# A change to a kernel

A Trainium2 kernel in raw Bass for eight cores. Each change is traced through the code before it is run; then its result is given, and at the end why.

## The inputs

From the reference program:

~~~python
D_MODEL = 1024
BATCH = 1
SEQ = 1024
DEPTH = 1
FOURIER_GROUPS = 8
FOURIER_GROUP_DIM = 128
FOURIER_WIDTH = FOURIER_GROUPS * FOURIER_GROUP_DIM
ATTN_HEAD_DIM = 64
N_HEADS = D_MODEL // (2 * ATTN_HEAD_DIM)
QK_WIDTH = N_HEADS * 2 * ATTN_HEAD_DIM
V_WIDTH = N_HEADS * 2 * ATTN_HEAD_DIM
IN_WIDTH = FOURIER_WIDTH + 2 * QK_WIDTH + V_WIDTH
N_BRANCHES = 2
D_FF = ((-(-8 * D_MODEL // 3) + 255) // 256) * 256
PLE_DIM = 256
Q_BLOCK = 128
RMS_EPS = 1e-6
kernel_name = "hybrid_fnet_diffattn_encoder_block"
_drawn_inputs = setup_inputs
def setup_inputs(seed: int = 0) -> dict:
    key = jax.random.key(seed)
    ks = jax.random.split(key, 24)
    f32 = jnp.float32
    def w(k, shape, fan_in):
        return jax.random.normal(k, shape, f32) * (fan_in ** -0.5)
    def gain(k, shape):
        return 1.0 + 0.02 * jax.random.normal(k, shape, f32)
    L = DEPTH
    return {
        "x": jax.random.normal(ks[0], (BATCH, SEQ, D_MODEL), f32),
        "p": jax.random.normal(ks[1], (DEPTH, BATCH, SEQ, PLE_DIM), f32),
        "g_mix": gain(ks[2], (L, D_MODEL)),
        "w_in": w(ks[3], (L, D_MODEL, IN_WIDTH), D_MODEL),
        "lambda_q1": 0.1 * jax.random.normal(ks[4], (L, ATTN_HEAD_DIM), f32),
        "lambda_k1": 0.1 * jax.random.normal(ks[5], (L, ATTN_HEAD_DIM), f32),
        "lambda_q2": 0.1 * jax.random.normal(ks[6], (L, ATTN_HEAD_DIM), f32),
        "lambda_k2": 0.1 * jax.random.normal(ks[7], (L, ATTN_HEAD_DIM), f32),
        "g_subln": gain(ks[8], (L, 2 * ATTN_HEAD_DIM)),
        "w_fourier_out": w(ks[9], (L, FOURIER_WIDTH, D_MODEL), FOURIER_WIDTH),
        "w_attn_out": w(ks[10], (L, V_WIDTH, D_MODEL), V_WIDTH),
        "w_branch_gate": w(ks[11], (L, D_MODEL, N_BRANCHES * D_MODEL), D_MODEL),
        "b_branch_gate": 0.02 * jax.random.normal(ks[12], (L, N_BRANCHES * D_MODEL), f32),
        "w_o": w(ks[13], (L, D_MODEL, D_MODEL), D_MODEL),
        "g_ffn": gain(ks[14], (L, D_MODEL)),
        "w_ffn_gate": w(ks[15], (L, D_MODEL, D_FF), D_MODEL),
        "w_ffn_up": w(ks[16], (L, D_MODEL, D_FF), D_MODEL),
        "w_ffn_down": w(ks[17], (L, D_FF, D_MODEL), D_FF),
        "g_ple": gain(ks[18], (L, D_MODEL)),
        "w_ple_gate": w(ks[19], (L, D_MODEL, D_MODEL), D_MODEL),
        "w_ple_proj": w(ks[20], (L, PLE_DIM, D_MODEL), PLE_DIM),
        "g_final": gain(ks[21], (D_MODEL,)),
    }
def setup_inputs(seed=0):
    import zlib
    import numpy as np
    out = dict(_drawn_inputs(seed))
    spreads = {}
    factors = {'g_mix': 3.477,
     'lambda_k1': 4.497,
     'lambda_q2': 4.742,
     'g_subln': 6.993,
     'b_branch_gate': 8.0,
     'g_ffn': 4.655,
     'g_ple': 8.0,
     'g_final': 2.75}
    for name, (base, spread) in spreads.items():
        noise = np.random.default_rng([zlib.crc32(name.encode()), seed]).standard_normal(out[name].shape)
        drawn = base * np.exp(spread * noise) if base else spread * noise
        out[name] = __import__('jax').numpy.asarray(drawn.astype(out[name].dtype))
    for name, factor in factors.items():
        out[name] = (out[name] * factor).astype(out[name].dtype)
    return out
~~~

## The kernel

This version passes the check below. Parts that the changes do not touch are left out, as marked.

~~~python
from contextlib import ExitStack
import concourse.bass as bass
from concourse import mybir
F32 = mybir.dt.float32
F32R = mybir.dt.float32r
ALU = mybir.AluOpType
ACT = mybir.ActivationFunctionType
CORES = 8
P = 128
SEQ = 1024
D = 1024
KT = D // P
TT = SEQ // P
HALF = 512
MIRROR = P // 2
GROUPS = 8
HEADS = 8
HD = 64
PAIRS = HEADS // 2
D_FF = 2816
PLE = 256
EPS = 1e-6
LAMBDA_INIT = 0.8 - 0.6
NJ = -(-D_FF // HALF)
# ... lines 25 to 30 stand in the diff
    return [(name, per * q, per, c0, width) for q in range(KT // per)]
def row_chunks(name, first, count):
    return [(name, r, 1, 0, D) for r in range(first, first + count)]
# ... lines 34 to 50 left out
    elif kind in ("FG", "FU"):
        chunks = column_chunks({"FG": "w_ffn_gate", "FU": "w_ffn_up"}[kind], HALF * c, FF_WIDTH[c])
    elif kind in COLUMNS:
# ... lines 54 to 58 left out
    return chunks[n * s[2]:n * (s[2] + 1)]
COLUMNS = {"Q": ("w_in", D), "U": ("w_in", 0), "G": ("w_branch_gate", 0), "F": ("w_fourier_out", 0),
           "A": ("w_attn_out", 0), "O": ("w_o", 0), "PG": ("w_ple_gate", 0)}
# ... lines 62 to 90 stand in the diff
    for j in range(1, NJ):
        out += unit("FG", j) + [("gT", j - 1)] + unit("FU", j) + (unit("D", j - 1) if j < NJ - 1 else [("D", j - 1, 0)])
    out += [("gT", NJ - 1), ("D", NJ - 1, 0), ("D", NJ - 1, 1), ("x2T", 0), ("PP", 0, 0), ("x2T", 1), ("PP", 0, 1)]
    return out + [("PG", 0, 0), ("PG", 1, 0), ("PG", 0, 1), ("PG", 1, 1)]
SCHEDULE = schedule()
STEP = {s: i for i, s in enumerate(SCHEDULE)}
STREAM, USER = [], []
FIRST, COUNT = {}, {}
for _s in SCHEDULE:
    FIRST[_s], COUNT[_s] = len(STREAM), len(step_weights(_s))
    STREAM += step_weights(_s)
    USER += [_s] * COUNT[_s]
# ... lines 103 to 109 stand in the diff
TURN = {s: n for n, s in enumerate([("V", 0, 0), ("V", 0, 1)] + KEYS_OF_HALF[0] + KEYS_OF_HALF[1])}
TURN_BANK = dict(zip(TURN, (0, 1, 6, 2, 7, 3)))
for _s in SCHEDULE:
    if _s in TURN:
        continue
    _t = _s if _s[0] in "KV" else _s[:2]
    if _s[0] in "KV" or _s[0] in "QUGFO" and _s[2] == 0:
# ... lines 117 to 123 stand in the diff
ST_AT = {s: n for n, s in enumerate(s for s in SCHEDULE if s[0] in ("oT", "mT", "x1T", "pT", "gT", "x2T"))}
ST_BANK = {"oT": (2, 3), "mT": (2, 3), "x1T": (0, 1), "pT": (4,), "gT": (6, 7) * 3, "x2T": (6, 7)}
def used_up():
    done, count = {}, 0
    for s in SCHEDULE:
        if s[0] in ("K", "V", "PS"):
# ... lines 130 to 137 left out
def last_step(j):
    s = USER[j]
    if s[0] == "K":
        return (*s[:2], 1)
    if s[0] == "V":
        return (*s[:2], 3)
    if s[:2] == ("D", NJ - 1):
        return (*s[:2], 1)
    return s
def freed_by(j):
    s = USER[j]
    if s[0] == "K":
        return "k_done", 2 * s[1] + 2
    if s[0] == "V":
        return "v_done", 4 * s[1] + 4
    if s[0] == "PS":
        return "a_done", s[1] + 1 if s[1] < SUMS - 1 else SUMS + 1
# ... lines 155 to 172 stand in the diff
    return sum(RAW_HOME[i][0] == RAW_HOME[j][0] for i in RAW_HOME if i <= j)
def makes_until(s):
    here = STEP[s]
# ... lines 176 to 181 stand in the diff
    return min(makes_until(s), max([0] + [FIRST[a] + COUNT[a] for a in ahead if COUNT[a]]))
def tiles(ap):
    return ap.rearrange("p (f c) -> p f c", c=P)
def encoder_layer(nc, x, xt, p, stream, cols_in, consts_in, g_mix, b_branch_gate, g_ffn, g_ple, g_final,
                  chan_in, pos_in, distance_in, out):
    ctx = ExitStack()
    with ctx:
# ... lines 189 to 191 left out
        def place(name, at, shape, dt=F32):
            size = 4
            for n in shape[1:]:
                size *= n
            assert at % 32 == 0 and at + size <= arena_bytes, (name, at, size)
            return nc.alloc_sbuf_tensor_at(name, shape, dt, offset=base + at)
        def sem(name):
            return ctx.enter_context(nc.semaphore(name))
# ... lines 200 to 208 stand in the diff
        x_tiles = [place(f"x_tile{t}", x_home[t] * K, [P, D]) for t in range(TT)]
        xs_of = [HALVES] + list(range(HALVES))
        xs_lo = [place(f"xs_lo{c}", x_home[t] * K, [P, D], F32R) for c, t in enumerate(xs_of)]
        x_squares = [place(f"x_squares{r}", (128 + 4 * r) * K, [P, D]) for r in range(4)]
        pos_raw = place("pos_raw", 192 * K, [P, SUMS, P])
        pos_lo = place("pos_lo", 192 * K, [P, SUMS, P], F32R)
# ... lines 215 to 239 left out
        wt_hi = place("wt_hi", 168 * K, [P, TT, P], F32R)
        wt_lo = place("wt_lo", 172 * K, [P, TT, P], F32R)
        distance = place("distance", 176 * K, [P, SEQ])
# ... lines 243 to 248 stand in the diff
        o_part = place("o_part", 205 * K, [P, P])
        o_sum = place("o_sum", 205 * K + 512, [P, P])
        used = [206 * K + 256]
# ... lines 252 to 254 left out
        x_mean, x_rstd, x_sign = column("x_mean", TT), column("x_rstd", TT), column("x_sign", HALVES)
        x_ratio, slots, slot_part = column("x_ratio", HALVES), column("slots", 2 * GROUPS), column("slot_part", GROUPS)
        cols = column("cols", KT + HEADS + HALVES + 2)
        gain_col, q_scale = cols[:, 0:KT], cols[:, KT:KT + HEADS]
# ... lines 259 to 299 left out
        def bank(i, lo=0, hi=HALF):
            return banks[:, i, lo:hi]
        def half(n):
            return slice(n * HALF, (n + 1) * HALF)
        own = (slice(0, HD), slice(HD, P))
        x_in = [sem(f"x_in{t}") for t in range(TT)]
        xt_in = [sem(f"xt_in{k}") for k in range(KT)]
        gain_in, col_in, consts_ld, pos_ld = sem("gain_in"), sem("col_in"), sem("consts_ld"), sem("pos_ld")
        distance_ld, chan_ld, late_in = sem("distance_ld"), sem("chan_ld"), sem("late_in")
# ... lines 309 to 314 stand in the diff
        x_roots, x_sqd, x_signs, x_ratios, combed = sem("x_roots"), sem("x_sqd"), sem("x_signs"), sem("x_ratios"), sem("combed")
        pos_hid, pos_lod = sem("pos_hid"), sem("pos_lod")
        a_done, a_copied = sem("a_done"), sem("a_copied")
        k_done, v_done, turn_read = sem("k_done"), sem("v_done"), sem("turn_read")
        k_scaleds, k_his, k_los, v_his = sem("k_scaleds"), sem("k_his"), sem("k_los"), sem("v_his")
        q_tp, q_his, q_los = sem("q_tp"), sem("q_his"), sem("q_los")
        lam_dots, lam_exped, lam_ready, sub_ready = sem("lam_dots"), sem("lam_exped"), sem("lam_ready"), sem("sub_ready")
        score_done, biased, max_ready, exped = sem("score_done"), sem("biased"), sem("max_ready"), sem("exped")
        inv_done, coef_done, diff_done = sem("inv_done"), sem("coef_done"), sem("diff_done")
        t_done, t_his, t_los = sem("t_done"), sem("t_his"), sem("t_los")
        pv_done, o_parted, o_summed = sem("pv_done"), sem("o_parted"), sem("o_summed")
        o_sq, o_inv, o_done = sem("o_sq"), sem("o_inv"), sem("o_done")
        at_done, at_hid, at_lod = sem("at_done"), sem("at_hid"), sem("at_lod")
        chan_hid, chan_lod, ut_done = sem("chan_hid"), sem("chan_lod"), sem("ut_done")
        ut_hid, ut_lod, slot_step = sem("ut_hid"), sem("ut_lod"), sem("slot_step")
        slot_done, slot_hid, slot_lod = sem("slot_done"), sem("slot_hid"), sem("slot_lod")
        ch_done, ft_hid, ft_lod = sem("ch_done"), sem("ft_hid"), sem("ft_lod")
        st_done, st_his, st_los = sem("st_done"), sem("st_his"), sem("st_los")
        sig_done, gated, m_done, xg_done = sem("sig_done"), sem("gated"), sem("m_done"), sem("xg_done")
        x_added, r_sq, r_summed, r_inv = sem("x_added"), sem("r_sq"), sem("r_summed"), sem("r_inv")
        silu_done, gu_done, d_half = sem("silu_done"), sem("gu_done"), sem("d_half")
# ... lines 336 to 339 left out
        def ge(eng, s, value):
            if value > 0:
                eng.wait_ge(s, value)
# ... lines 343 to 353 left out
        gates = (gate_f, gate_a)
# ... lines 355 to 362 left out
        def st_dst(s):
            kind, n = s
            part = slice(4 * n, 4 * n + 4)
# ... lines 366 to 376 left out
        def st_bank(s):
            return bank(ST_BANK[s[0]][s[1]], 0, P * st_width(s))
        @block.sync
        def _(sp):
            def load_chunk(j):
                at, _, event = RAW_HOME[j]
                if event:
# ... lines 384 to 390 stand in the diff
                sp.dma_start(gain_ffn[:], g_ffn).then_inc(late_in, 16)
                sp.dma_start(p_raw[:], p).then_inc(late_in, 16)
                sp.dma_start(gain_ple[:], g_ple).then_inc(late_in, 16)
                sp.dma_start(gain_final[:], g_final).then_inc(late_in, 16)
            def load_channels():
                sp.wait_ge(a_done, SUMS + 1)
                sp.dma_start(chan_raw[:], chan_in).then_inc(chan_ld, 16)
            def load_distance():
                sp.wait_ge(a_copied, 2)
# ... lines 400 to 412 stand in the diff
            for t in X_ORDER:
                if t != HALVES:
                    sp.wait_ge(n_lo, (x_home[t] - 144) // 4 + 1)
                sp.dma_start(x_tiles[t][:], x[t]).then_inc(x_in[t], 16)
                if t == HALVES:
# ... lines 418 to 428 stand in the diff
                sp.dma_start(out[:, half(n)], y[:, half(n)]).then_inc(out_stored, 16)
            sp.wait_ge(out_stored, 32)
        @block.gpsimd
        def _(pool):
# ... lines 433 to 443 left out
            for n, t in enumerate(X_ORDER):
                pool.wait_ge(x_sqd if t in SQUARES_DVE else x_sq, SQ_AT[t] + 1)
# ... lines 446 to 477 left out
        def _(act):
            made = [0]
            def chunk_hi(j):
                at, _, event = HI_HOME[j]
                if event:
                    act.wait_ge(signal[event[0]], event[1])
                if USER[j] == ("PS", 0):
                    act.wait_ge(x_in[HALVES], 16)
                    nc.scalar.copy(w_hi_buf[at][:], x_tiles[HALVES][:]).then_inc(w_hi, 1)
                elif USER[j][0] == "PS":
                    c = USER[j][1]
                    act.wait_ge(combed, c)
                    nc.scalar.copy(w_hi_buf[at][:], x_tiles[c - 1][:]).then_inc(w_hi, 1)
                else:
                    act.wait_ge(raw_in[RAW_HOME[j][0]], 16 * loads(j))
                    nc.scalar.copy(w_hi_buf[at][:], w_raw[RAW_HOME[j][0]][:]).then_inc(w_hi, 1)
            def his_until(n):
                for j in range(made[0], n):
                    chunk_hi(j)
                made[0] = max(made[0], n)
            def square(src, dst, mean, done, width=D):
# ... lines 499 to 507 stand in the diff
                act.wait_ge(x_inv, X_ORDER.index(t) + 1)
                nc.scalar.activation(pos_hi[:, c, :], pos_raw[:, c, :], ACT.Copy, scale=x_rstd[:, t:t + 1])\
                    .then_inc(pos_hid, 1)
            def values_hi(s):
# ... lines 512 to 515 left out
                for i in range(2):
                    t = 2 * s[2] + i
                    ins = nc.scalar.activation(v2[:, t, 0, :], turn_bank(s)[:, 2 * P * i:2 * P * (i + 1)],
                                               ACT.Copy, scale=x_rstd[:, t:t + 1])
                ins.then_inc(v_his, 1)
            def turned_hi(k):
                act.wait_ge(xt_in[k], 16)
                nc.scalar.activation(h_hi[:, :, k, :], xt_tiles[k][:].rearrange("p (t n) -> p t n", n=P), ACT.Copy,
                                     scale=gain_col[:, k:k + 1]).then_inc(n_hi, 1)
            def keys_hi(s):
# ... lines 526 to 544 stand in the diff
            his_until(7)
# ... lines 546 to 551 stand in the diff
            position_hi(4)
            for s in SCHEDULE:
                kind, c = s[:2]
                if kind == "K" and c >= 2:
                    keys_hi(s)
# ... lines 557 to 563 stand in the diff
                    heads = slice(4 * c, 4 * c + 4)
                    nc.scalar.copy(q_hi[:, heads, :], tiles(bank(4 + c))).then_inc(q_his, 1)
                elif kind == "V" and s != ("V", 0, 0):
                    values_hi(s)
                elif kind == "S":
                    for i in range(2):
                        col = slice(2 * c + i, 2 * c + i + 1)
                        act.wait_ge(max_ready, 2 * c + i + 1)
                        nc.scalar.activation(probs[i][:], probs[i][:], ACT.Exp, bias=neg_max[:, col],
                                             scale=2.0 ** -(c + 1), accum_out=exp_sum[:, col]).then_inc(exped, 1)
                elif kind == "T":
                    act.wait_ge(t_done, T_AT[s] + 1)
                    ge(act, pv_done, c)
                    nc.scalar.copy(wt_hi[:, 4 * s[2]:4 * s[2] + 4, :], tiles(bank(4))).then_inc(t_his, 1)
                elif kind == "PV":
                    act.wait_ge(pv_done, c + 1)
                    ge(act, o_done, c)
                    nc.scalar.copy(o_part[:], bank(5, P, 2 * P)).then_inc(o_parted, 1)
# ... lines 582 to 587 left out
                elif kind == "UT":
                    act.wait_ge(ut_done, c + 1)
                    waves = tiles(bank(2 + c))
                    part = slice(4 * c, 4 * c + 4)
# ... lines 592 to 605 left out
                if s in GATES:
                    act.wait_ge(turn_read, TURN["G", GATES[s]] + 1)
                    gate = gates[GATES[s] // 2][:, half(GATES[s] % 2)]
# ... lines 609 to 641 left out
        def _(dve):
            made = [0]
            def lo_part(dst, src, hi):
                return nc.vector.tensor_tensor(dst, src, hi.bitcast(F32), ALU.subtract)
            def chunk_lo(j):
                hi = w_hi_buf[HI_HOME[j][0]][:]
                dve.wait_ge(w_hi, j + 1)
                if USER[j] == ("PS", 0):
                    lo_part(xs_lo[0][:], x_tiles[HALVES][:], hi).then_inc(w_lo, 1)
                elif USER[j][0] == "PS":
                    c = USER[j][1]
                    lo_part(xs_lo[c][:], x_tiles[c - 1][:], hi).then_inc(w_lo, 1)
                else:
                    at = RAW_HOME[j][0]
                    lo_part(w_lo_buf[at][:], w_raw[at][:], hi).then_inc(w_lo, 1)
            def los_until(n):
                for j in range(made[0], n):
                    chunk_lo(j)
                made[0] = max(made[0], n)
            def comb(t):
                dve.wait_ge(x_ratios, t + 1)
                if t in SQUARES_DVE:
                    dve.wait_ge(x_sqd, SQ_AT[t] + 1)
                nc.vector.scalar_tensor_tensor(x_tiles[t][:], x_tiles[HALVES + t][:], x_ratio[:, t:t + 1], x_tiles[t][:],
# ... lines 666 to 672 stand in the diff
                dve.wait_ge(pos_hid, c + 1)
                nc.vector.scalar_tensor_tensor(pos_lo[:, c, :], pos_raw[:, c, :], x_rstd[:, t:t + 1],
                                               pos_hi[:, c, :].bitcast(F32), ALU.mult, ALU.subtract).then_inc(pos_lod, 1)
            def values_lo(s):
                dve.wait_ge(v_his, 4 * s[1] + s[2] + 1)
                for i in range(2):
                    t = 2 * s[2] + i
                    ins = nc.vector.scalar_tensor_tensor(
                        v2[:, t, 1, :], turn_bank(s)[:, 2 * P * i:2 * P * (i + 1)], x_rstd[:, t:t + 1],
                        v2[:, t, 0, :].bitcast(F32), ALU.mult, ALU.subtract)
                ins.then_inc(turn_read, 1)
            def turned_lo(k):
                dve.wait_ge(n_hi, k + 1)
                nc.vector.scalar_tensor_tensor(h_lo[:, :, k, :], xt_tiles[k][:].rearrange("p (t n) -> p t n", n=P),
                                               gain_col[:, k:k + 1], h_hi[:, :, k, :].bitcast(F32),
                                               ALU.mult, ALU.subtract).then_inc(n_lo, 1)
            def keys_scaled(s):
                c, part = s[1], half(s[2])
# ... lines 691 to 693 left out
            def keys_lo(s):
                c, part = s[1], half(s[2])
                dve.wait_ge(k_his, K_AT[s] + 1)
                lo_part(k_lo[c % 2][:, part], k_scaled[c % 2][:, part], k_hi[c % 2][:, part]).then_inc(k_los, 1)
            def queries(c):
                dve.wait_ge(chunk_done, USED["Q", c, 1])
                nc.vector.scalar_tensor_tensor(
                    tiles(q_nat[:, half(c)]), tiles(turn_bank(("Q", c))), x_rstd[:, 0:1],
                    q_scale[:, 4 * c:4 * c + 4].unsqueeze(2).broadcast_to([P, 4, P]), ALU.mult, ALU.mult)\
                    .then_inc(turn_read, 1)
            def query_los(c):
# ... lines 705 to 716 stand in the diff
                nc.vector.tensor_tensor_reduce(lam_rows[2 * r], lam_rows[2 * r], lam_rows[2 * r + 1], 1.0, 0.0,
                                               ALU.mult, ALU.add, lam_dot[:, r:r + 1]).then_inc(lam_dots, 1)
# ... lines 719 to 736 stand in the diff
                sum0, sum1 = exp_sum[:, 2 * h:2 * h + 1], exp_sum[:, 2 * h + 1:2 * h + 2]
                col = slice(h, h + 1)
                dve.wait_ge(exped, 2 * h + 2)
# ... lines 740 to 757 left out
            def slot_lows():
                dve.wait_ge(slot_hid, 2)
                dve.wait_ge(ut_lod, 4)
                for lo, hi, part in ((cos_lo[:, :, 1, 0:1], cos_hi[:, :, 1, 0:1], slots[:, 0:GROUPS]),
                                     (sin_lo[:, :, 0:1], sin_hi[:, :, 0:1], slots[:, GROUPS:])):
                    lo_part(lo, part.unsqueeze(2), hi).then_inc(slot_lod, 1)
            for s in SCHEDULE:
                kind, c = s[:2]
                if kind == "K" and c >= 2:
                    keys_scaled(s)
                elif kind == "RT":
# ... lines 769 to 791 stand in the diff
                elif kind == "S":
                    if c == 0:
                        dve.wait_ge(distance_ld, 16)
                        dve.wait_ge(lam_ready, 1)
                    for i in range(2):
                        col = slice(2 * c + i, 2 * c + i + 1)
                        dve.wait_ge(score_done, 2 * c + i + 1)
# ... lines 799 to 806 left out
                elif kind == "T":
                    dve.wait_ge(t_his, T_AT[s] + 1)
                    part = (slice(None), slice(4 * s[2], 4 * s[2] + 4), slice(None))
                    lo_part(wt_lo[part], tiles(bank(4)), wt_hi[part]).then_inc(t_los, 1)
                elif kind == "AT":
                    dve.wait_ge(at_hid, c + 1)
                    part = (slice(None), slice(4 * c, 4 * c + 4), slice(None))
                    lo_part(at_lo[part], tiles(bank(c)), at_hi[part]).then_inc(at_lod, 1)
                elif kind == "OS":
                    dve.wait_ge(o_parted, c + 1)
                    nc.vector.tensor_tensor(o_sum[:], bank(5, 0, P), o_part[:], ALU.add).then_inc(o_summed, 1)
# ... lines 818 to 822 left out
                elif kind == "G" and s[2] == 1:
                    dve.wait_ge(*product_done(s))
                    dve.wait_ge(bias_in[c // 2], 16)
                    gate = gates[c // 2][:, half(c % 2)]
                    nc.vector.scalar_tensor_tensor(gate, turn_bank(("G", c)), x_rstd[:, 0:1], gate,
                                                   ALU.mult, ALU.add).then_inc(turn_read, 1)
                elif kind == "U" and s[2] == 1:
                    dve.wait_ge(*product_done(s))
                    nc.vector.tensor_copy(u_nat[:, half(c)], turn_bank(("U", c))).then_inc(turn_read, 1)
                elif kind == "UT":
                    waves = tiles(bank(2 + c))
                    part = slice(4 * c, 4 * c + 4)
                    dve.wait_ge(ut_hid, 2 * c + 2)
                    lo_part(cos_lo[:, part, :, :], waves[:, :, 0:MIRROR].unsqueeze(2).broadcast_to([P, 4, 2, MIRROR]),
                            cos_hi[:, part, :, :]).then_inc(ut_lod, 1)
# ... lines 838 to 843 stand in the diff
                        part = (slice(None), slice(4 * n, 4 * n + 4), slice(None))
                        lo_part(ft_lo[part], tiles(bank(n)), ft_hi[part]).then_inc(ft_lod, 1)
                elif kind == "F" and s[2] == 1:
                    dve.wait_ge(*product_done(s))
                    dve.wait_ge(sig_done, c + 1)
                    nc.vector.tensor_tensor(gated_f[:, half(c)], turn_bank(("F", c)), gate_f[:, half(c)], ALU.mult)\
                        .then_inc(turn_read, 1)
                elif s in MERGES:
                    n = MERGES[s]
                    dve.wait_ge(*product_done(("A", n, 3)))
                    dve.wait_ge(sig_done, 3 + n)
                    nc.vector.tensor_tensor(gated_a[:, half(n)], bank(n), gate_a[:, half(n)], ALU.mult).then_inc(gated, 1)
                    dve.wait_ge(gated, n + 1)
                    dve.wait_ge(turn_read, TURN["F", n] + 1)
# ... lines 858 to 903 left out
        def _(pe):
            def passes(out_ap, a_hi, a_lo, b_hi, b_lo, first, last):
                for q, (a, b) in enumerate(((a_hi, b_hi), (a_hi, b_lo), (a_lo, b_hi))):
                    ins = nc.tensor.matmul(out_ap, a, b, start=first and q == 0, stop=last and q == 2)
# ... lines 908 to 913 left out
            def columns(s, out_ap, a_hi, a_lo, width=HALF):
                per = CHUNK // width
                for q in range(COUNT[s]):
                    hi, lo = chunk(FIRST[s] + q, width)
                    for i in range(per):
                        k = per * (COUNT[s] * s[2] + q) + i
                        ins = passes(out_ap, a_hi[:, k, :], a_lo[:, k, :], hi[:, i, :], lo[:, i, :],
                                     k == 0, k == KT - 1)
                    ins.then_inc(chunk_done, 1)
            def transposes(out_bank, src, n, done):
                for f in range(n):
                    ins = nc.tensor.transpose(bank(out_bank, f * P, (f + 1) * P), src[:, f * P:(f + 1) * P], ident)
                ins.then_inc(done, 1)
# ... lines 927 to 930 left out
            def keys(s):
# ... lines 932 to 934 left out
                for k in range(KT):
                    ins = passes(tiles(turn_bank(s)), hi[:, k, :], lo[:, k, :], h_hi[:, toks, k, :],
                                 h_lo[:, toks, k, :], k == 0, k == KT - 1)
                ins.then_inc(k_done, 1)
            def first_keys():
                weights = [[b[:].rearrange("p (k n) -> p k n", n=P) for b in
# ... lines 941 to 954 stand in the diff
                            if k == KT - 1 and rows is h_lo:
                                ins.then_inc(k_done, 1)
            def position_sums(t):
                pe.wait_ge(pos_lod, t + 1)
                hi, lo = chunk(FIRST["PS", t], D)
                for n in range(2):
                    ins = passes(bank(4 + n), pos_hi[:, t, :], pos_lo[:, t, :], hi[:, 0, half(n)], lo[:, 0, half(n)],
                                 t == 0, t == SUMS - 1)
                    if t == SUMS - 1 or n == 1:
                        ins.then_inc(a_done, 1)
            def rstd_turns(n):
                pe.wait_ge(consts_ld, 16)
                pe.wait_ge(x_inv, TT)
                pe.wait_ge(turn_read, n + 1)
                for t in range(4 * n, 4 * n + 4):
# ... lines 970 to 975 stand in the diff
                if s in FIRST_KEYS:
                    continue
                if turn_of(s) is not None:
# ... lines 979 to 985 left out
                elif kind == "V":
                    parts = [chunk(FIRST[kind, c, 0] + q, 2 * P) for q in range(2)]
                    for i in range(2):
                        t = 2 * s[2] + i
                        for k in range(KT):
                            hi, lo = parts[k // 4]
                            ins = passes(turn_bank(s)[:, 2 * P * i:2 * P * (i + 1)], h_hi[:, t, k, :],
                                         h_lo[:, t, k, :], hi[:, k % 4, :], lo[:, k % 4, :], k == 0, k == KT - 1)
                    ins.then_inc(v_done, 1)
# ... lines 995 to 1012 left out
                elif kind == "CH":
                    pe.wait_ge(slot_lod, 2)
                    pe.wait_ge(chan_lod, 1)
                    for n in range(2):
# ... lines 1017 to 1020 left out
                        for side in range(2):
                            ins = passes(sums[:, :, side * MIRROR:(side + 1) * MIRROR], chan_hi[:, 1 + side, :],
# ... lines 1023 to 1027 left out
                elif kind == "S":
# ... lines 1029 to 1035 left out
                    for n in range(2):
                        for m, (q, part) in enumerate(((q_hi, 0), (q_hi, 1), (q_lo, 0))):
                            for i, rows in enumerate(own):
                                ins = nc.tensor.matmul(bank(2 * i + n), q[rows, c, :], keys_of[part][rows, half(n)],
# ... lines 1040 to 1102 left out
                elif kind == "D":
# ... lines 1104 to 1108 left out
                    for i in range(n_rows):
# ... lines 1110 to 1112 left out
                        for n in (s[2],) if last else range(2):
                            ins = passes(bank(4 + n),
# ... lines 1115 to 1120 left out
                elif kind == "PP":
# ... lines 1122 to 1125 left out
                    for n in range(2):
                        ins = passes(bank(n), pt_hi[:, k, :], pt_lo[:, k, :], hi[:, 0, half(n)], lo[:, 0, half(n)],
# ... lines 1128 to 1167 left out
def kernel(**inputs):
# ... lines 1169 to 1172 left out
    stream = _np.empty((len(STREAM_AT), P, CHUNK), _np.float32)
    for j, at in STREAM_AT.items():
        name, k, n, c0, width = STREAM[j]
        part = _np.asarray(inputs[name])[0, k * P:(k + n) * P, c0:c0 + width]
        stream[at] = part.reshape(n, P, width).transpose(1, 0, 2).reshape(P, CHUNK)
    x, p = _np.asarray(inputs["x"])[0], _np.asarray(inputs["p"])[0, 0]
    def rows(a):
# ... lines 1180 to 1185 stand in the diff
    for c in range(CORES):
        fixed = shape_constants(c)
        cols = _np.concatenate([g_cols, fixed["q_scale"], fixed["sign"], fixed["paired"], 1 - fixed["paired"]], 1)
        consts = _np.concatenate([fixed["ident"], rows(inputs["g_subln"]), *lams], 1)
        maps.append({"in_x_dram": _np.ascontiguousarray(x[token_order(c)].reshape(TT, P, D)),
# ... lines 1191 to 1204 left out
~~~

## The check

Each version is built for the chip and then run in the instruction-level simulator with its race detector on. The run must end, and the outputs must be finite and agree with the reference within bounds. A version can fail by a data race, a semaphore race, a deadlock, NaN or inf, wrong values, a read of memory that it has not written, or a refusal by the build. The simulator fills memory that was never written with NaN and refuses most reads of bytes that still belong to an earlier tile.

## Change 1, to the kernel above

~~~diff
--- before.py
+++ after.py
@@ -25,6 +25,8 @@
 FF_WIDTH = [min(HALF, D_FF - HALF * j) for j in range(NJ)]
 CHUNK = 1024
 HI_SLOTS = 6
+NEAR = 3
+IDLE_TURNS = 18
 RAW_SLOTS = 10
 def column_chunks(name, c0, width=HALF):
     per = CHUNK // width
@@ -62,29 +64,29 @@
 FIRST_KEYS = [("K", c, n) for c in range(2) for n in range(2)]
 HALVES = TT // 2
 SUMS = HALVES + 1
-SQUARES_DVE = (HALVES - 2, HALVES - 1)
+SQUARES_DVE = (HALVES - 2,)
 X_ORDER = [t for n in range(HALVES) for t in (HALVES + n, n)]
 def schedule():
     def unit(kind, c):
         return [(kind, c, n) for n in range(parts(kind))]
-    out = FIRST_KEYS + [("V", 0, 0), ("V", 0, 1), ("PS", 0), ("PS", 1), ("PS", 2), ("RT", 0), ("PS", 3), ("RT", 1), ("PS", 4)]
-    out += [("Q", 0, 0), ("AT", 0), ("Q", 0, 1), ("AT", 1)] + unit("U", 0) + unit("Q", 1) + [("QT", 0)]
-    out += unit("U", 1) + [("QT", 1), ("UT", 0)] + unit("G", 0) + [("UT", 1), ("V", 0, 2)] + unit("G", 1)
-    out += [("CH", 0), ("V", 0, 3), ("S", 0)] + unit("F", 0) + unit("F", 1)
+    out = FIRST_KEYS + [("V", 0, 0), ("V", 0, 1), ("PS", 0), ("PS", 1), ("RT", 0), ("PS", 2), ("RT", 1), ("PS", 3), ("PS", 4)]
+    out += [("Q", 0, 0), ("AT", 0), ("Q", 0, 1), ("AT", 1), ("Q", 1, 0)] + unit("U", 0) + [("Q", 1, 1), ("QT", 0)]
+    out += [("U", 1, 0), ("QT", 1), ("U", 1, 1), ("G", 0, 0), ("UT", 0), ("G", 0, 1), ("UT", 1)] + unit("G", 1)
+    out += [("CH", 0), ("V", 0, 2)] + unit("F", 0) + [("S", 0), ("V", 0, 3)] + unit("F", 1)
     for p in range(PAIRS):
         a, b = 2 * p, 2 * p + 1
         if p == 0:
-            out += [("T", a, 0), ("S", b), ("T", a, 1)] + unit("G", 2)
+            out += [("T", a, 0), ("S", b), ("G", 2, 0), ("T", a, 1), ("G", 2, 1)]
         else:
-            out += [("V", p, 0), ("T", a, 0), ("S", b), ("T", a, 1), ("V", p, 1), ("V", p, 2)]
+            out += [("V", p, 0), ("T", a, 0), ("S", b), ("V", p, 1), ("T", a, 1), ("V", p, 2)]
         if p < PAIRS - 1:
             out += [("V", p, 3)] if p else []
             out += [("K", a + 2, 0), ("PV", a), ("T", b, 0), ("OS", a), ("K", a + 2, 1), ("ON", a), ("T", b, 1),
                     ("K", b + 2, 0), ("S", a + 2), ("PV", b), ("OS", b), ("K", b + 2, 1), ("ON", b)]
         else:
-            out += [("oT", 0), ("V", p, 3), ("A", 0, 0), ("PV", a), ("T", b, 0), ("OS", a), ("A", 0, 1), ("ON", a),
-                    ("T", b, 1), ("A", 1, 0), ("PV", b), ("OS", b), ("G", 3, 0), ("ON", b)]
-    out += [("oT", 1), ("A", 1, 1), ("A", 0, 2), ("A", 0, 3), ("G", 3, 1), ("mT", 0), ("A", 1, 2), ("A", 1, 3)]
+            out += [("oT", 0), ("V", p, 3), ("A", 0, 0), ("A", 0, 1), ("PV", a), ("T", b, 0), ("OS", a), ("G", 3, 0),
+                    ("ON", a), ("T", b, 1), ("A", 1, 0), ("PV", b), ("OS", b), ("G", 3, 1), ("ON", b)]
+    out += [("oT", 1), ("A", 1, 1), ("A", 0, 2), ("A", 0, 3), ("A", 1, 2), ("mT", 0), ("A", 1, 3)]
     out += [("O", 0, 0), ("O", 0, 1), ("mT", 1), ("O", 1, 0), ("O", 1, 1), ("O", 0, 2), ("O", 0, 3), ("O", 1, 2)]
     out += [("x1T", 0), ("O", 1, 3), ("pT", 0)]
     out += [("FG", 0, 0), ("x1T", 1), ("FU", 0, 0), ("FG", 0, 1), ("FU", 0, 1)]
@@ -103,7 +105,7 @@
 N_CHUNKS = len(STREAM)
 STREAM_AT = {j: n for n, j in enumerate(j for j in range(N_CHUNKS) if STREAM[j][0] != "x")}
 MERGES = {("A", 0, 3): 0, ("A", 1, 3): 1}
-MAKES_CHUNKS = {_s: _after[0][-1] != "T" and _after[0] not in ("CH", "OS", "ON")
+MAKES_CHUNKS = {_s: (_after[0][-1] != "T" or _after[0] == "RT") and _after[0] not in ("CH", "OS", "ON")
                 and _after not in MERGES and _second not in MERGES
                 for _s, _after, _second in zip(SCHEDULE, SCHEDULE[1:] + [("end",)], SCHEDULE[2:] + [("end",)] * 2)}
 KEYS_OF_HALF = [[("K", c, n) for c in range(2)] for n in range(2)]
@@ -117,7 +119,7 @@
         TURN[_t] = len(TURN)
         TURN_BANK[_t] = 6 + TURN[_t] % 2
 TURN_FREE = {t: max([0] + [TURN[o] + 1 for o in TURN if TURN[o] < TURN[t] and TURN_BANK[o] == TURN_BANK[t]]) for t in TURN}
-GATES = {("G", 1, 0): 0, ("V", 0, 3): 1, ("A", 1, 1): 2, ("G", 3, 1): 3}
+GATES = {("G", 1, 0): 0, ("V", 0, 2): 1, ("V", PAIRS - 1, 3): 2, ("A", 0, 2): 3}
 T_AT = {s: n for n, s in enumerate(s for s in SCHEDULE if s[0] == "T")}
 K_AT = {s: n for n, s in enumerate(s for s in TURN if s[0] == "K")}
 SQ_AT = {t: n for on in (False, True) for n, t in enumerate(t for t in X_ORDER if (t in SQUARES_DVE) == on)}
@@ -155,18 +157,19 @@
     last = last_step(j)
     return "chunk_done", USED[last] - (FIRST[s] + COUNT[s] - 1 - j)
 def homes(pool, chunks):
-    free = {at: (-1 if step is None else STEP[step], event) for at, step, event in pool}
+    free = {at: (-1 if step is None else STEP[step], event) for at, step, event, _ in pool}
+    until = {at: len(SCHEDULE) if step is None else STEP[step] for at, _, _, step in pool}
     out = {}
     for j in chunks:
-        at = min(free, key=lambda a: free[a][0])
+        at = min((a for a in free if STEP[last_step(j)] < until[a]), key=lambda a: free[a][0])
         out[j] = (at, *free[at])
         free[at] = (STEP[last_step(j)], freed_by(j))
     return out
 LAST_S, LAST_V = ("S", HEADS - 1), ("V", PAIRS - 1, 3)
-HI_POOL = [(64 + 4 * r, None, None) for r in range(HI_SLOTS)]
-RAW_POOL = [(88 + 4 * r, None, None) for r in range(RAW_SLOTS)]
-RAW_POOL += [(at, LAST_S, ("score_done", 2 * HEADS)) for at in (184, 188)]
-RAW_POOL += [(at, LAST_V, ("v_done", 4 * PAIRS)) for at in (8, 12, 16, 20)]
+HI_POOL = [(64 + 4 * r, None, None, None) for r in range(HI_SLOTS)] + [(184, None, None, ("QT", 0))]
+RAW_POOL = [(88 + 4 * r, None, None, None) for r in range(RAW_SLOTS)]
+RAW_POOL += [(at, LAST_S, ("score_done", 2 * HEADS), None) for at in (184, 188)]
+RAW_POOL += [(at, LAST_V, ("v_done", 4 * PAIRS), None) for at in (8, 12, 16, 20)]
 HI_HOME = homes(HI_POOL, range(N_CHUNKS))
 RAW_HOME = homes(RAW_POOL, [j for j in range(N_CHUNKS) if USER[j][0] != "PS"])
 def loads(j):
@@ -176,6 +179,9 @@
     n = 0
     while n < N_CHUNKS and HI_HOME[n][1] <= here:
         n += 1
+    if STEP["oT", 0] <= here < STEP["x1T", 1]:
+        after = next(FIRST[a] for a in SCHEDULE[here + 1:] if COUNT[a])
+        n = min(n, after + NEAR)
     return n
 def needed_until(s):
     ahead = SCHEDULE[STEP[s] + 1:STEP[s] + 2]
@@ -200,9 +206,9 @@
         K = 1024
         h_hi = place("h_hi", 0, [P, TT, KT, P], F32R)
         h_lo = place("h_lo", 32 * K, [P, TT, KT, P], F32R)
-        w_hi_buf = {at: place(f"w_hi{at}", at * K, [P, CHUNK], F32R) for at, _, _ in HI_POOL}
-        w_raw = {at: place(f"w_raw{at}", at * K, [P, CHUNK]) for at, _, _ in RAW_POOL}
-        w_lo_buf = {at: place(f"w_lo{at}", at * K, [P, CHUNK], F32R) for at, _, _ in RAW_POOL}
+        w_hi_buf = {at: place(f"w_hi{at}", at * K, [P, CHUNK], F32R) for at, *_ in HI_POOL}
+        w_raw = {at: place(f"w_raw{at}", at * K, [P, CHUNK]) for at, *_ in RAW_POOL}
+        w_lo_buf = {at: place(f"w_lo{at}", at * K, [P, CHUNK], F32R) for at, *_ in RAW_POOL}
         xt_tiles = [place(f"xt_tile{k}", (144 + 4 * k) * K, [P, SEQ]) for k in range(KT)]
         x_home = {HALVES: 180, **{t: 160 + 4 * t for t in range(HALVES)},
                   **{HALVES + t: 144 + 4 * t for t in range(1, HALVES)}}
@@ -243,6 +249,7 @@
         q_hi = place("q_hi", 180 * K, [P, HEADS, P], F32R)
         q_lo = place("q_lo", 184 * K, [P, HEADS, P], F32R)
         o_nat = place("o_nat", 200 * K, [P, D])
+        zeros = place("zeros", 200 * K, [P, HALF], F32R)
         consts = place("consts", 204 * K, [P, 2 * P + 4 * HD])
         ident, sub_gain = consts[:, 0:P], consts[:, P:2 * P]
         lam_rows = [consts[:, 2 * P + HD * r:2 * P + HD * (r + 1)] for r in range(4)]
@@ -309,6 +316,9 @@
         bias_in = [sem(f"bias_in{n}") for n in range(2)]
         raw_in = {at: sem(f"raw_in{at}") for at in w_raw}
         w_hi, w_lo, chunk_done = sem("w_hi"), sem("w_lo"), sem("chunk_done")
+        zeros_set, early_hi, early_lo = sem("zeros_set"), sem("early_hi"), sem("early_lo")
+        keys_in = [[sem(f"keys_in{c}_{n}") for n in range(2)] for c in range(2)]
+        x0_in = [sem(f"x0_in{n}") for n in range(2)]
         x_sq, x_inv = sem("x_sq"), sem("x_inv")
         pool_ready, shift_done = sem("pool_ready"), sem("shift_done")
         n_hi, n_lo, rstd_turned, rstd_ready = sem("n_hi"), sem("n_lo"), sem("rstd_turned"), sem("rstd_ready")
@@ -384,7 +394,7 @@
                     sp.wait_ge(signal[event[0]], event[1])
                 sp.dma_start(w_raw[at][:], stream[STREAM_AT[j]]).then_inc(raw_in[at], 16)
             def load_bias(n, gate):
-                sp.dma_start(gate[:], b_branch_gate[:, n * D:(n + 1) * D]).then_inc(bias_in[n], 16)
+                sp.dma_start(gate[:], b_branch_gate[n]).then_inc(bias_in[n], 16)
             def load_late():
                 sp.wait_ge(score_done, 2 * HEADS)
                 sp.dma_start(x_own[:], x[0]).then_inc(late_in, 16)
@@ -400,13 +410,19 @@
                 sp.wait_ge(q_tp, 2)
                 sp.dma_start(distance[:], distance_in).then_inc(distance_ld, 16)
                 load_bias(1, gate_a)
+            def load_keys(c, n):
+                sp.dma_start(w_raw[RAW_HOME[c][0]][:, half(n)], stream[STREAM_AT[c]][:, half(n)]).then_inc(keys_in[c][n], 16)
             sp.dma_start(cols[:], cols_in).then_inc(col_in, 16)
-            keys0, keys1, values = FIRST["K", 0, 0], FIRST["K", 1, 0], FIRST["V", 0, 0]
-            load_chunk(keys0)
-            for k in range(KT):
+            values = FIRST["V", 0, 0]
+            load_keys(0, 0)
+            for n in range(2):
+                sp.dma_start(xt_tiles[0][:, half(n)], xt[0][:, half(n)]).then_inc(x0_in[n], 16)
+            load_keys(1, 0)
+            for k in range(1, KT):
                 sp.dma_start(xt_tiles[k][:], xt[k]).then_inc(xt_in[k], 16)
-                if k == 0:
-                    load_chunk(keys1)
+                if k == 1:
+                    load_keys(0, 1)
+                    load_keys(1, 1)
             load_chunk(values)
             load_chunk(values + 1)
             sp.dma_start(pos_raw[:], pos_in).then_inc(pos_ld, 16)
@@ -418,11 +434,12 @@
                     sp.dma_start(consts[:], consts_in).then_inc(consts_ld, 16)
             sp.dma_start(gain_mix[:], g_mix).then_inc(gain_in, 16)
             early = [(STEP["PS", SUMS - 1], load_channels), (STEP["QT", 1], load_distance), (STEP[LAST_S], load_late)]
-            for n, j in enumerate(sorted(set(RAW_HOME) - {keys0, keys1, values, values + 1})):
+            for n, j in enumerate(sorted(set(RAW_HOME) - {0, 1, values, values + 1})):
                 while early and RAW_HOME[j][1] >= early[0][0]:
                     early.pop(0)[1]()
                 load_chunk(j)
-                if n == 5:
+                if n == 9:
+                    sp.wait_ge(k_done, 4)
                     load_bias(0, gate_f)
             for n in range(2):
                 sp.wait_ge(y_done[n], 1)
@@ -499,9 +516,9 @@
                 nc.scalar.activation(dst, src, ACT.Square, scale=width ** -0.5, accum_out=mean).then_inc(done, 1)
             def square_x(t):
                 n = SQ_AT[t]
-                ge(act, x_sq, n - 3)
+                ge(act, x_sq, n - 2)
                 act.wait_ge(x_in[t], 16)
-                square(x_tiles[t][:], x_squares[n % 4][:], x_mean[:, t:t + 1], x_sq)
+                square(x_tiles[t][:], x_squares[n % 3][:], x_mean[:, t:t + 1], x_sq)
             def position_hi(c):
                 t = xs_of[c]
                 act.wait_ge(pos_ld, 16)
@@ -526,19 +543,30 @@
                 c, part = s[1], half(s[2])
                 act.wait_ge(turn_read, TURN[s] + 1)
                 nc.scalar.copy(k_hi[c % 2][:, part], k_scaled[c % 2][:, part]).then_inc(k_his, 1)
-            his_until(1)
+            def early_keys_hi(c, n):
+                act.wait_ge(keys_in[c][n], 16)
+                ins = nc.scalar.copy(w_hi_buf[HI_HOME[c][0]][:, half(n)], w_raw[RAW_HOME[c][0]][:, half(n)])
+                ins.then_inc(w_hi if n else early_hi, 1)
+            early_keys_hi(0, 0)
             act.wait_ge(col_in, 16)
-            for k in range(KT):
+            for n in range(2):
+                act.wait_ge(x0_in[n], 16)
+                nc.scalar.activation(h_hi[:, 4 * n:4 * n + 4, 0, :], xt_tiles[0][:, half(n)].rearrange("p (t n) -> p t n", n=P),
+                                     ACT.Copy, scale=gain_col[:, 0:1]).then_inc(early_hi if n == 0 else n_hi, 1)
+            early_keys_hi(1, 0)
+            turned_hi(1)
+            early_keys_hi(0, 1)
+            early_keys_hi(1, 1)
+            made[0] = 2
+            for k in range(2, KT):
                 turned_hi(k)
-                if k == 0:
-                    his_until(2)
             his_until(4)
             square_x(4)
             his_until(5)
             square_x(0)
             square_x(5)
+            square_x(1)
             position_hi(0)
-            square_x(1)
             his_until(6)
             position_hi(1)
             square_x(6)
@@ -546,6 +574,7 @@
             position_hi(2)
             square_x(7)
             values_hi(("V", 0, 0))
+            square_x(3)
             his_until(8)
             position_hi(3)
             his_until(9)
@@ -557,7 +586,8 @@
                 elif kind == "RT":
                     act.wait_ge(rstd_turned, c + 1)
                     nc.scalar.copy(rstd_row[:, half(c)], bank(c)).then_inc(rstd_ready, 1)
-                    for keys in KEYS_OF_HALF[c]:
+                elif s == ("Q", 0, 1):
+                    for keys in KEYS_OF_HALF[0] + KEYS_OF_HALF[1]:
                         keys_hi(keys)
                 elif kind == "QT":
                     act.wait_ge(q_tp, c + 1)
@@ -666,7 +696,7 @@
                                                ALU.mult, ALU.add).then_inc(combed, 1)
             def square_x(t):
                 dve.wait_ge(x_in[t], 16)
-                nc.vector.tensor_tensor_reduce(x_squares[2 + SQ_AT[t]][:], x_tiles[t][:], x_tiles[t][:], 1.0 / D, 0.0,
+                nc.vector.tensor_tensor_reduce(x_squares[3][:], x_tiles[t][:], x_tiles[t][:], 1.0 / D, 0.0,
                                                ALU.mult, ALU.add, x_mean[:, t:t + 1]).then_inc(x_sqd, 1)
             def position_lo(c):
                 t = xs_of[c]
@@ -705,12 +735,25 @@
                 dve.wait_ge(q_his, c + 1)
                 heads = slice(4 * c, 4 * c + 4)
                 lo_part(q_lo[:, heads, :], tiles(bank(4 + c)), q_hi[:, heads, :]).then_inc(q_los, 1)
-            los_until(1)
+            def early_keys_lo(c, n):
+                if n:
+                    dve.wait_ge(w_hi, c + 1)
+                else:
+                    dve.wait_ge(early_hi, 1 if c == 0 else 3)
+                part = half(n)
+                lo_part(w_lo_buf[RAW_HOME[c][0]][:, part], w_raw[RAW_HOME[c][0]][:, part],
+                        w_hi_buf[HI_HOME[c][0]][:, part]).then_inc(w_lo if n else early_lo, 1)
+            nc.vector.memset(zeros[:].bitcast(F32), 0.0).then_inc(zeros_set, 1)
+            early_keys_lo(0, 0)
             dve.wait_ge(col_in, 16)
-            for k in range(KT):
+            turned_lo(0)
+            early_keys_lo(1, 0)
+            turned_lo(1)
+            early_keys_lo(0, 1)
+            early_keys_lo(1, 1)
+            made[0] = 2
+            for k in range(2, KT):
                 turned_lo(k)
-                if k == 0:
-                    los_until(2)
             los_until(4)
             dve.wait_ge(consts_ld, 16)
             for r in range(2):
@@ -719,18 +762,17 @@
             comb(0)
             los_until(5)
             position_lo(0)
+            comb(1)
             los_until(6)
-            comb(1)
             position_lo(1)
             square_x(2)
             los_until(7)
+            position_lo(2)
             comb(2)
-            position_lo(2)
-            square_x(3)
             values_lo(("V", 0, 0))
             los_until(8)
+            position_lo(3)
             comb(3)
-            position_lo(3)
             los_until(9)
             position_lo(4)
             def diff(h):
@@ -769,23 +811,22 @@
                     dve.wait_ge(rstd_ready, c + 1)
                     for keys in KEYS_OF_HALF[c]:
                         keys_scaled(keys)
-                elif s == ("PS", SUMS - 1):
-                    for keys in KEYS_OF_HALF[0] + KEYS_OF_HALF[1]:
-                        keys_lo(keys)
+                elif s == ("Q", 0, 0):
                     dve.wait_ge(gain_in, 16)
                     dve.wait_ge(a_done, SUMS + 1)
                     for n in range(2):
                         nc.vector.tensor_tensor(a_nat[:, half(n)], bank(4 + n), gain_mix[:, half(n)], ALU.mult)\
                             .then_inc(a_copied, 1)
+                elif s == ("U", 0, 0):
+                    for keys in KEYS_OF_HALF[0] + KEYS_OF_HALF[1]:
+                        keys_lo(keys)
                 elif kind == "Q" and s[2] == 1:
                     queries(c)
                 elif kind == "QT":
                     query_los(c)
                 elif kind == "V" and s != ("V", 0, 0):
+                    values_lo(s)
                     if s == ("V", 0, 2):
-                        slot_lows()
-                    values_lo(s)
-                    if s == ("V", 0, 3):
                         dve.wait_ge(lam_exped, 1)
                         nc.vector.scalar_tensor_tensor(neg_lam[:], lam_exp[:, 1:2], -LAMBDA_INIT, lam_exp[:, 0:1],
                                                        ALU.add, ALU.subtract).then_inc(lam_ready, 1)
@@ -838,6 +879,8 @@
                     lo_part(sin_lo[:, part, :], waves[:, :, MIRROR:P], sin_hi[:, part, :]).then_inc(ut_lod, 1)
                     if c == 1:
                         slot_values()
+                elif s == ("G", 1, 0):
+                    slot_lows()
                 elif kind == "CH":
                     for n in range(2):
                         dve.wait_ge(ft_hid, n + 1)
@@ -941,14 +984,22 @@
                             (w_hi_buf[HI_HOME[j][0]], w_lo_buf[RAW_HOME[j][0]])]
                            for j in (FIRST["K", 0, 0], FIRST["K", 1, 0])]
                 for k in range(KT):
-                    pe.wait_ge(n_hi, k + 1)
+                    if k:
+                        pe.wait_ge(n_hi, k + 1)
+                    if k == KT // 2:
+                        pe.wait_ge(w_lo, 2)
                     for part, rows in ((0, h_hi), (1, h_hi), (0, h_lo)):
                         if part == 0 and rows is h_lo:
                             pe.wait_ge(n_lo, k + 1)
                         for s in FIRST_KEYS:
                             c, n = s[1:]
-                            if k == 0 and n == 0 and rows is h_hi:
-                                pe.wait_ge(w_lo if part else w_hi, FIRST["K", c, 0] + 1)
+                            if k == 0 and part:
+                                pe.wait_ge(early_lo, c + 1)
+                            elif k == 0 and rows is h_hi:
+                                if (c, n) == (0, 1):
+                                    pe.wait_ge(n_hi, 1)
+                                else:
+                                    pe.wait_ge(early_hi, 2 + c)
                             ins = nc.tensor.matmul(tiles(turn_bank(s)), weights[c][part][:, k, :],
                                                    rows[:, 4 * n:4 * n + 4, k, :], start=k == 0 and part == 0 and rows is h_hi,
                                                    stop=k == KT - 1 and rows is h_lo)
@@ -970,6 +1021,9 @@
                     ins = nc.tensor.transpose(bank(n, t % 4 * P, (t % 4 + 1) * P),
                                               x_rstd[:, t:t + 1].broadcast_to([P, P]), ident)
                 ins.then_inc(rstd_turned, 1)
+            pe.wait_ge(zeros_set, 1)
+            for _ in range(IDLE_TURNS):
+                nc.tensor.matmul(bank(0), zeros[:, 0:P], zeros[:], start=True, stop=True)
             first_keys()
             for s in SCHEDULE:
                 kind, c = s[:2]
@@ -1180,6 +1234,8 @@
         a = _np.asarray(a).reshape(1, -1)
         return _np.broadcast_to(a, (P, a.shape[1]))
     shared = {f"in_{n}_dram": _np.ascontiguousarray(rows(inputs[n])) for n in ROWS}
+    gates = _np.asarray(inputs["b_branch_gate"]).reshape(2, D)
+    shared["in_b_branch_gate_dram"] = _np.ascontiguousarray(_np.stack([rows(g) for g in gates]))
     g_cols = _np.asarray(inputs["g_mix"]).reshape(KT, P).T
     lams = [rows(inputs[f"lambda_{n}"]) for n in ("q1", "k1", "q2", "k2")]
     maps = []
~~~

### Trace

1. Diff, in order:
- Constants NEAR and IDLE_TURNS.
- SQUARES_DVE cut to tile 2; SCHEDULE reordered (PS/RT, Q/U/G, S, V, A); MAKES_CHUNKS lets a step before RT make chunks; GATES moved.
- `homes` takes an expiry step; HI_POOL gains a slot at 184 KiB until ("QT", 0); `makes_until` gets a cap.
- `zeros` placed at 200 KiB; semaphores zeros_set, early_hi, early_lo, keys_in, x0_in.
- Sync queue: bias rows load from `b_branch_gate[n]`; chunks 0 and 1 and xt tile 0 load in halves; the gate bias load moves from n == 5 to n == 9 with `k_done` 4.
- ScalarE: x_squares ring of 3, early key halves, keys_hi moved to ("Q", 0, 1).
- VectorE: memset of zeros, early key halves, comb/position order, keys_lo at ("U", 0, 0), slot_lows at ("G", 1, 0).
- TensorE: new waits in first_keys, 18 idle matmuls into bank 0.
- Host: bias reshaped to two row blocks.

2. early_hi. ScalarE order: keys (0,0) half gives early_hi 1; h_hi tokens 0..3 of k=0 gives 2; tokens 4..7 gives n_hi 1; keys (1,0) half gives 3; turned_hi(1) gives n_hi 2; then w_hi 1 and w_hi 2. TensorE at k=0, part 0, h_hi: step (0,0) waits early_hi 2, (0,1) waits n_hi 1, (1,0) and (1,1) wait early_hi 3. The weights for k=0..3 lie in columns 0..511, the first half, and (1,1) also needs tokens 4..7, covered by the n_hi wait just before. The counts match.

3. early_lo. `early_keys_lo(0, 0)` waits early_hi 1, (1,0) waits 3. TensorE waits early_lo c+1 at part 1. At k=4 it waits `w_lo` 2, given by `early_keys_lo(0, 1)` and `(1, 1)`, which themselves wait w_hi 1 and 2. The hi second halves are therefore covered through w_lo. `turned_lo(0)` waits n_hi 1, after both x0_in waits on ScalarE's strict FIFO queue. Closed.

4. Zeros. VectorE's first instruction writes all 512 columns and increments zeros_set; TensorE waits 1 before its 18 matmuls. Bank 0 then takes the first key product, with `start` on its first matmul, and TensorE's matmuls complete in program order. The region at 200 KiB is shared with gate_f, whose load now waits `k_done` 4, and with o_nat, which is written much later, after those matmuls have fed the first keys. Does memset through an F32 view give a legal operand? It is a memset in SBUF by VectorE, likely legal. Likely closed.

5. x_squares ring. ScalarE now squares seven tiles, n=0..6, in slots n % 3, each with `ge(act, x_sq, n - 2)`: at n=3 it waits x_sq 1, the square of n=0, the prior user of slot 0. At n=6 it waits 4, the square of n=3. VectorE uses slot 3 alone, once. X_ORDER is 4,0,5,1,6,2,7,3; the call order without 2 is 4,0,5,1,6,7,3 and matches SQ_AT. Closed.

6. Chunk loads: who raises raw_in for the first two chunks? Before, `load_chunk(keys0)` and `load_chunk(keys1)` ended in `.then_inc(raw_in[at], 16)`. Now both are loaded by `load_keys`, whose two half-width DMAs end in `.then_inc(keys_in[c][n], 16)`. The set for the later loop is `sorted(set(RAW_HOME) - {0, 1, values, values + 1})`, so `load_chunk` is never called for chunk 0 or 1. Their homes get no raw_in increment from them.

7. Who counts those loads? `loads(j)` returns `sum(RAW_HOME[i][0] == RAW_HOME[j][0] for i in RAW_HOME if i <= j)`. That line lies at 173, between the hunks at 155..172 and 176, so it is unchanged. RAW_HOME is built over every chunk whose user is not PS, so it still contains 0 and 1; `load_keys` itself reads RAW_HOME[c][0]. Chunk 0 is still counted as a load of its home.

8. Homes by hand. RAW_POOL starts with ten slots at key -1: 88, 92, ..., 124. Chunk 0 takes 88, chunk 1 takes 92, value chunks 2 and 3 take 96 and 100. Chunks 4..8 are the five PS chunks, which have no raw home. Chunks 9..14 take 104..124. For chunk 15 the smallest key is that of slot 88: `last_step(0)` is ("K", 0, 1), STEP 1. Slots 92 (STEP 3) and the value slots are later, and the added pool slots carry LAST_S or LAST_V. Chunk 15 gets home 88 with event `k_done`, 2. All raw expiry values are None, so the new filter excludes nothing.

9. The wait at chunk 15. The sync queue waits k_done 2, loads chunk 15 and raises raw_in[88] from 0 to 16. ScalarE's `chunk_hi(15)` does `act.wait_ge(raw_in[RAW_HOME[j][0]], 16 * loads(j))`; loads(15) counts chunks 0 and 15, so the value is 32. In the earlier code raw_in[88] stood at 16 from chunk 0 and reached 32. Here it stands at 16.

10. Can another load lift it to 32? Only the next chunk placed in slot 88 increments the same semaphore. Its `load_chunk` first waits the event set by `homes` from `freed_by(15)`, namely the completion count of chunk 15's matmuls. Those need chunk 15's hi part, which is the ScalarE copy behind the wait for 32. The sync queue therefore waits for TensorE, TensorE for ScalarE, and ScalarE for the sync queue. Slot 92 repeats it for the chunk that follows chunk 1. The first chunk affected is in the Q/U weights, so every run reaches it. No printed line gives a compensating increment; `keys_in` is waited on only by `early_keys_hi`.

11. Values in front of that point. Chunks 2, 3 (slots 96, 100) and 9..14 are first loads and wait 16, which `load_chunk` supplies. PS chunks wait x_in or combed. The program thus runs through position sums and the first Q weights before it stalls. A wait above the reached value is no out-of-order increment, so it is a stall, not a semaphore race.

12. Remaining places. The keys' lo part moved to ("U", 0, 0) waits k_his, which ScalarE gives at ("Q", 0, 1), one schedule region earlier; the a_nat copy keeps its `a_done` wait. `slot_lows` at ("G", 1, 0) waits slot_hid 2, whose increment sits in left-out lines. HI slot 184 expires before ("QT", 0), where q_lo is first written after q_his; q_his comes from that step. In the comb reorder, `comb(2)` keeps its x_sqd wait with `square_x(2)` ahead of it. The bias stack has shape [2, P, D], and `b_branch_gate[n]` fits the [P, D] gate if the left-out tensor declaration takes the new shape. None of these produces an earlier failure in the printed lines.

13. Weighing. The stall at chunk 15 follows from printed arithmetic: 16 reached, 32 required, and the only further increment lies behind the blocked copy. It does not depend on timing. The forecast is a deadlock, with ScalarE waiting on raw_in of slot 88.

Verdict before the run: it deadlocks (chance of passing: 4 in 100).

### Result

The version deadlocked.

~~~text
DeadlockException: Deadlock detected!
simulate(): machine quiescent with 35 timeline(s) still parked — deadlock:
  core 0 I-1597: parked on SemWait { wait: SyncWait { sync_type: semaphore, id: 141, ant_name: Some("w_hi"), wait_mode: sem_ge_imm, wait_value: Some(16), wait_reg: None }, receive_overhead_ns: 7 }
  core 0 I-2701: parked on SemWait { wait: SyncWait { sync_type: semaphore, id: 172, ant_name: Some("turn_read"), wait_mode: sem_ge_imm, wait_value: Some(7), wait_reg: None }, receive_overhead_ns: 12 }
  core 0 I-279: parked on SemWait { wait: SyncWait { sync_type: semaphore, id: 143, ant_name: Some("chunk_done"), wait_mode: sem_ge_imm, wait_value: Some(7), wait_reg: None }, receive_overhead_ns: 0 }
[cut]
~~~

## Trying a fix

Steps 6 to 10 found the stall: chunk 15 wants raw_in 32 where 16 is reached, so w_hi stays at 15 and the printed wait for 16 parks; chunk_done 7 is chunk 15's own product. The cut list hides ScalarE's wait. `loads` must skip chunks 0 and 1. The same kind of slip sits in the turns, behind turn_read 7.

~~~diff
--- before.py
+++ after.py
@@ -116,5 +116,5 @@
         continue
     _t = _s if _s[0] in "KV" else _s[:2]
-    if _s[0] in "KV" or _s[0] in "QUGFO" and _s[2] == 0:
+    if _s[0] in "KV" or _s[0] in "QUGFO" and _s[2] == (_s[0] != "O"):
         TURN[_t] = len(TURN)
         TURN_BANK[_t] = 6 + TURN[_t] % 2
@@ -174,5 +174,5 @@
 RAW_HOME = homes(RAW_POOL, [j for j in range(N_CHUNKS) if USER[j][0] != "PS"])
 def loads(j):
-    return sum(RAW_HOME[i][0] == RAW_HOME[j][0] for i in RAW_HOME if i <= j)
+    return sum(RAW_HOME[i][0] == RAW_HOME[j][0] for i in RAW_HOME if 2 <= i <= j)
 def makes_until(s):
     here = STEP[s]
~~~

Chunk 15 now waits for 16, which its own load gives. Turns were numbered Q1, U0 by first part, yet VectorE reads U0 before Q1, so count 8 would release bank 7 before Q1 is read. Numbering by the read part gives U0 7 and Q1 8; Q1 then waits for Q0's read, which needs only earlier products. Left-out waits, the slot_hid order or buffer overlaps may still hide a fault, so the odds are moderate. Chance of passing: 70 in 100.

The patched version passed the check.

The run confirms that both edits together pass; the patched version was not run on a chip. The patch cures the stall. The turn edit was not tested alone, so the run does not prove it. It gives up an overlap: Q1 moves to bank 6 and waits for Q0's read, while U0 moves to bank 7. Listing ("Q", 1, 1) before `unit("U", 0)` would also align the turns, at the cost of the interleaving.

## Why change 1 failed

A wait for at least a count can pass only if increments that do not themselves depend on the wait reach that count, so a helper that computes the count must include exactly the loads that raise its semaphore. This rule comes from the code. Before the change `load_chunk(keys0)` and `load_chunk(keys1)` raised `raw_in`, and the same `loads` was right.

A second rule covers the turns: a single count such as `turn_read` names a certain read only if that read is always among the first that many; numbering the turns in the order of the reads ensures it. The old schedule put both parts of U0 before Q1, so the two orders agreed. In the failing version U1, which shares bank 7 with Q1, waits for a count that the reads of Q0 and U0 reach without Q1's. No run showed this fault by itself.

A chip would hang on the first fault too: the Trainium skill's page on debugging hangs names unsatisfiable semaphore waits as a cause.

The trace in hindsight. The trace's forecast was right. Steps 6 to 10 decided it; slot 88, 16 reached, 32 required and `k_done` 2 all recount correctly.

Step 4 is false in "Bank 0 then takes the first key product": `TURN_BANK` gives bank 0 to ("V", 0, 0) and bank 6 to ("K", 0, 0). Also false there is "after those matmuls have fed the first keys": the idle matmuls feed nothing. Its conclusion survives.

Step 12 left `slot_hid` and the bias declaration to left-out lines; the deadlock did not settle them, but the patched version passed with both as they stood.

The trace never compared TURN order with read order: Q1 has turn 7 and U0 turn 8, yet U0 is read first. The deadlock stopped the run before U1 could reach that wait. The turn edit gives U0 turn 7 and Q1 turn 8, so U1 still waits for 8 but now shares bank 7 with U0, whose read is the eighth. It would not remove the deadlock, since chunk 15 still goes to slot 88 and the old `loads` would still ask for 32. The parked wait for `turn_read` 7 does not show the numbering fault, as the text before the fix may suggest: 7 is the right count for Q0's read, and that read is missing only because of the stall.

To carry over. When the first loads of a reused buffer move to another semaphore, recompute the wait of that buffer's next user and check that the helper counting earlier loads leaves the moved ones out. When a schedule is reordered, check also that turns are numbered in the order in which they are read.
